# A change to a kernel

A Trainium2 kernel in Tile. Each change is traced through the code before it is run; then its result is given, and at the end why.

## The inputs

From the reference program:

~~~python
D_MODEL = 1024
BATCH = 1
SEQ = 256
DEPTH = 2
N_META = 16
N_A_LAYERS = DEPTH // 2
N_B_LAYERS = DEPTH - N_A_LAYERS
CONV_W = 3
N_HEADS = 8
QK_NOPE_DIM = 128
QK_ROPE_DIM = 64
V_DIM = 128
Q_RANK = 384
KV_RANK = 256
ROPE_THETA = 10000.0
Q_BLOCK = 128
N_GROUPS = 8
EXPERTS_PER_GROUP = 8
N_EXPERTS = N_GROUPS * EXPERTS_PER_GROUP
TOP_K_IN_GROUP = 2
D_EXPERT = 256
EXPERT_BLOCK = 128
NORM_EPS = 1e-6
MIX_WIDTH = 2 * D_MODEL
HEAD_DIM = 128
HGRN_WIDTH = MIX_WIDTH // 2
NSA_WIDTH = MIX_WIDTH - HGRN_WIDTH
HGRN_HEADS = HGRN_WIDTH // HEAD_DIM
NSA_HEADS = NSA_WIDTH // HEAD_DIM
NSA_KV_GROUPS = 2
NSA_HEADS_PER_GROUP = NSA_HEADS // NSA_KV_GROUPS
KV_WIDTH = NSA_KV_GROUPS * HEAD_DIM
N_BRANCHES = 3
HGRN_CHUNK = 64
CMP_BLOCK = 32
CMP_STRIDE = 16
SEL_BLOCK = 64
N_SELECT = 16
WINDOW = 512
ROPE_THETA_2 = 500000.0
ROT_DIM = HEAD_DIM // 4
FORCE_SCORE = 1e4
IN_COLS = sum(IN_SPLITS)
_drawn_inputs = setup_inputs
def setup_inputs(seed=0):
    out = dict(first_inputs(seed))
    for name, value in second_inputs(seed + 1).items():
        if name != "x":
            out[name + "_2"] = value
    return out
def setup_inputs(seed=0):
    import zlib
    import numpy as np
    out = dict(_drawn_inputs(seed))
    spreads = {}
    factors = {'kv_norm_g': 6.676,
     'ckv_norm_g': 6.503,
     'cq_norm_g': 8.0,
     'cmp_pos_k_2': 8.0,
     'cmp_b1_k_2': 64.0,
     'cmp_b1_v_2': 8.0}
    for name, (base, spread) in spreads.items():
        noise = np.random.default_rng([zlib.crc32(name.encode()), seed]).standard_normal(out[name].shape)
        drawn = base * np.exp(spread * noise) if base else spread * noise
        out[name] = __import__('jax').numpy.asarray(drawn.astype(out[name].dtype))
    for name, factor in factors.items():
        out[name] = (out[name] * factor).astype(out[name].dtype)
    return out
~~~

## The kernel

This version passes the check below. Parts that the changes do not touch are left out, as marked.

~~~python
from contextlib import ExitStack, contextmanager
from itertools import chain
import numpy as np
import concourse.bass as bass
import concourse.tile as tile
from concourse import mybir
from concourse.bass import ds
F32 = mybir.dt.float32
BF16 = mybir.dt.bfloat16
F32R = mybir.dt.float32r
I32 = mybir.dt.int32
U32 = mybir.dt.uint32
AF = mybir.ActivationFunctionType
ALU = mybir.AluOpType
AX = mybir.AxisListType
PSUM = bass.MemoryType.PSUM
D = 1024
KT = 8
S = 256
META = 16
T = META + S
TILES = ((0, 16), (16, 128), (144, 128))
NE = 64
FE = 256
CAP = 32
BIG = 512
MAXOV = 16
# ... lines 28 to 34 stand in the diff
OFF = {}
_o = 0
for _n, _w in SPLITS:
    OFF[_n] = _o
    _o += _w
def const_arrays():
    f = np.float32
    p = np.arange(128)
    c0, c1, c2 = {}, {}, {}
    c0["ident"] = np.eye(128)
    c0["ones"] = np.ones((128, 128))
    stack = np.zeros((128, CAP))
    stack[p, p % CAP] = 1
    c1["stack"] = stack
    c1["iota1"] = np.tile(np.arange(1, CAP + 1)[None], (128, 1))
    c1["emask"] = (p[:, None] // CAP == np.arange(4)[None])
    c1["pcol1"] = p[:, None] + np.ones((1, 1))
    c1["iota64"] = np.tile(np.arange(64)[None], (128, 1))
    c1["thr"] = np.tile(CAP * np.arange(1, 9)[None], (128, 1))
    ev, cv = np.meshgrid(np.arange(64), np.arange(1, 9), indexing="ij")
    c1["ovbase"] = np.tile((ev * BIG + cv * CAP).reshape(1, -1), (128, 1))
    c1["before"] = (p[:, None] < p[None, :])
    inv = f(10000.0) ** (-np.arange(0, 64, 2, dtype=f) / f(64))
    ang = (np.arange(T, dtype=f)[:, None] * inv[None, :]).astype(f)
    cos, sin = np.cos(ang).T, np.sin(ang).T
    c1["cosa"] = np.concatenate([cos, cos, cos, cos], 0)
    c1["sina"] = np.concatenate([-sin, sin, -sin, sin], 0)
    perm = np.zeros((128, 128))
    sw = (p // 64) * 64 + (p % 64 + 32) % 64
    perm[sw, p] = 1
    c1["perm"] = perm
    tri = np.where(p[None, :] <= p[:, None], 0.0, NEG)
    c1["mask"] = np.concatenate([np.zeros((128, T - 128)), tri], 1)
    stk = np.zeros((128, CAP))
    stk[p, p % CAP] = 1
    c2["stack"] = stk
    c2["mask"] = np.concatenate([np.zeros((128, 128)), tri], 1)
    n = np.arange(16)
    for b in range(2):
        c2[f"cm{b}"] = np.where((n[None, :] < 15) & (16 * n[None, :] + 31 <= p[:, None] + 128 * b), 0.0, NEG)
    c2["cval"] = np.stack([(p >= 31), np.ones(128)], 1)
    half = 16
    inv = f(500000.0) ** (f(-2.0) * np.arange(half, dtype=f) / f(32))
    for nm, pos in (("b", np.arange(S)), ("c", np.minimum(16 * n + 31, S - 1))):
        ang = (pos.astype(f)[:, None] * inv[None, :]).astype(f)
        cos, sin = np.cos(ang).T, np.sin(ang).T
        z = np.zeros((96, len(pos)))
        c2["cos" + nm] = np.concatenate([cos, cos, z + 1], 0)
        c2["sin" + nm] = np.concatenate([-sin, sin, z], 0)
    for L in LEVELS:
        t = p.reshape(-1, 2, L)[:, 1].reshape(1, 64)
# ... lines 86 to 100 left out
class Builder:
# ... lines 102 to 106 left out
    def wload(self, src, kt, cols):
        w = self.wp.tile([128, WSLOT], F32, name="w", tag="w")
# ... lines 109 to 111 left out
    def wload_flat(self, src):
        w = self.wp.tile([128, WSLOT], F32, name="w", tag="w")[:, :KT * 256]
        self.nc.sync.dma_start(out=w, in_=src)
        return w
    def wload_four(self, src):
        w = self.wp.tile([128, WSLOT], F32, name="w", tag="w")[:, :KT * 256]
        self.nc.sync.dma_start(out=w.rearrange("p (e k m) -> p e k m", e=4, k=2), in_=src)
        return w
    def half(self, name, dt=F32):
        if name in self.halves:
            return self.halves.pop(name)
        w = self.wp.tile([128, WSLOT], dt, name=name, tag="w")
        self.halves[name] = w[:, 1024:2048]
        return w[:, :1024]
    def slot(self, name, n=T, dt=F32):
        w = self.wp.tile([128, WSLOT], dt, name=name, tag="w")
        return w[:, :KT * n].rearrange("p (k t) -> p k t", k=KT)
# ... lines 129 to 132 left out
    def take(self):
# ... lines 134 to 136 left out
        self.ahead(self.depth)
        return w
    def make_plan(self):
# ... lines 140 to 145 left out
        def moe(layer, following):
# ... lines 147 to 169 left out
        moe(0, first_mla)
# ... lines 171 to 177 left out
        for half in range(2):
            for g in range(2):
                dense(a["w_o"][0, 512 * half:512 * half + 512], 512 * g, 512)
        moe(1, lambda: [dense(a["w_in_2"][0], OFF["hq"] + c, 256) for c in (0, 256)])
        for l in range(2):
# ... lines 183 to 190 left out
            for half in range(2):
                for g in range(4):
                    s = a["w_out_2"][l, 1024 * half:1024 * half + 1024]
# ... lines 194 to 196 left out
        self.depth = DEPTH['conv']
# ... lines 198 to 213 left out
    def banked(self, name, **tags):
        self.banks = tags
        return self.tc.tile_pool(name=name, bufs=1, space=PSUM)
# ... lines 217 to 245 left out
    def pair(self):
        return [self.wp.tile([128, WSLOT], F32R, name="w" + x, tag="w") for x in "hl"]
# ... lines 248 to 253 left out
    def split_rope(self, w, g):
        pair = [self.half("wk", F32R).rearrange("p (k j c) -> p k j c", k=KT, j=2) for _ in range(2)]
# ... lines 256 to 265 left out
    def split_x(self, name, src, n, g=None, new=None):
        l, h = self.slot(name, n, F32R), self.slot(name + "h", n, F32R)
# ... lines 268 to 333 left out
    def build(self):
        nc, tc, a = self.nc, self.tc, self.a
        with ExitStack() as st:
# ... lines 337 to 339 left out
            self.wp = st.enter_context(tc.tile_pool(name="wp", bufs=WBUFS))
            with ExitStack() as s1:
                self.start(st, s1)
                self.conv()
                self.dump("h1", self.hT)
                if self.stop == "conv":
                    return
                self.moe(0)
                self.dump("h2", self.hT)
                if self.stop == "moe0":
                    return
                self.mla()
                self.dump("h3", self.hT)
                if self.stop == "mla":
                    return
                self.moe(1)
                self.dump("h4", self.hT)
                if self.stop == "moe1":
                    return
            self.block2()
    def load_consts(self, pool, i):
        c = pool.tile([128, self.a[f"const{i}"].shape[1]], F32, name=f"const{i}")
        self.nc.sync.dma_start(out=c, in_=self.a[f"const{i}"])
        self.c.update({k: c[:, o:o + n] for k, (o, n) in self.lays[i].items()})
    def start(self, st, s1):
        nc, tc, a = self.nc, self.tc, self.a
        self.kp = kp = st.enter_context(tc.tile_pool(name="kp", bufs=1))
        self.cp = cp = s1.enter_context(tc.tile_pool(name="c1", bufs=1))
        self.c, self.vec = {}, {}
        self.mark("load")
        self.exp_ln()
        self.hT = self.slot("hT")
        with self.banked("ldp", mm=4) as self.pp:
            xs = []
            for i, (t0, n) in enumerate(TILES):
                x = self.half("x")
                nc.sync.dma_start(out=x[:n], in_=a["meta_tokens"] if i == 0 else a["x"][0, t0 - META:t0 - META + n])
                xs.append(x[:n])
                if i == 0:
                    self.load_consts(kp, 0)
            self.ident, self.ones = self.c["ident"], self.c["ones"]
            self.eps = kp.tile([128, 1], F32, name="eps")
            nc.vector.memset(self.eps, EPS)
            self.three = kp.tile([128, 1], F32, name="three")
            nc.vector.memset(self.three, 1.5)
            self.load_vectors(0, (
                ("mix", a["norm_mix_g"]), ("ffn", a["norm_ffn_g"]), ("conv", a["conv_w"][0, :, 0, :]),
                ("kv", a["kv_norm_g"]), ("fin", a["final_norm_g"]), ("ckv", a["ckv_norm_g"]), ("cq", a["cq_norm_g"])))
            self.ahead(self.depth)
            for k in range(KT):
                p = self.bank()
                for (t0, n), x in zip(TILES, xs):
                    nc.tensor.transpose(p[:, t0:t0 + n], x[:, 128 * k:128 * k + 128], self.ident[:n, :n])
# ... lines 393 to 399 stand in the diff
            L = v.shape[0] if len(v.shape) == 2 else 1
            n = int(np.prod(v.shape)) // 128
            rows = v.rearrange("(k p) -> k p" if len(v.shape) == 1 else "l (k p) -> (l k) p", p=128)
            nc.sync.dma_start(out=raw[o:o + n], in_=rows)
            for l in range(L):
                self.vec[name + (str(l) if len(v.shape) == 2 else "")] = cols[:, o + l * n // L:o + (l + 1) * n // L]
            o += n
        p = self.bank()
        nc.tensor.transpose(p[:, :o], raw[:o], self.ident[:o, :o])
        self.copy(cols[:, :o], p[:, :o])
    def start_more(self):
        nc, a, cp = self.nc, self.a, self.cp
        self.load_vectors(1, (
            ("pre", a["pre_norm_2"]), ("post", a["post_norm_2"]), ("lb", a["hgrn_lb_logits_2"]),
            ("out", a["hgrn_out_norm_2"]), ("b1k", a["cmp_b1_k_2"]), ("b1v", a["cmp_b1_v_2"])))
        self.gpk = []
        for l in range(2):
            self.gpk.append(cp.tile([128, KT], F32, name=f"gpk{l}"))
            nc.sync.dma_start(out=self.gpk[l], in_=a["norm_ffn_g"][l].rearrange("(p k) -> p k", k=KT))
        self.gg = self.kp.tile([128, KT], F32, name="gg")
        nc.vector.tensor_mul(self.gg, self.vec["fin"], self.vec["pre0"])
        self.lower_bounds(self.kp)
        self.load_consts(cp, 1)
        self.ones16 = cp.tile([128, 128], BF16, name="ones16")
        nc.gpsimd.tensor_copy(self.ones16, self.ones)
        self.before16 = cp.tile([128, 128], BF16, name="before16")
        nc.gpsimd.tensor_copy(self.before16, self.c["before"])
    def only2(self, hT):
        nc, tc = self.nc, self.tc
        with ExitStack() as st:
            self.make_plan()
            self.wp = st.enter_context(tc.tile_pool(name="wp", bufs=WBUFS))
            self.halves = {}
            with ExitStack() as s1:
                self.start(st, s1)
                with self.banked("ldp", mm=4) as self.pp:
                    self.start_more()
            self.ready = []
            self.plan_i = self.taken = 12 + 4 + 192 + 14 + 192
            nc.scalar.dma_start(out=self.hT, in_=hT)
            self.block2()
    def add_h(self, k, ps, t0=0):
        self.nc.vector.tensor_add(self.hT[:, k, t0:], self.hT[:, k, t0:], ps)
    def conv(self):
        nc, tc, a = self.nc, self.tc, self.a
        V = nc.vector
        self.mark("conv")
        with tc.tile_pool(name="cv", bufs=1) as cp, self.banked("cvp", mm=5, lg=1, tp=2) as self.pp:
            new = self.scratch(cp)[1]
            hn = self.split_x("hn", self.hT, T, self.vec["mix0"], new)
            self.presplit(2)
            cw = [self.vec[f"conv{s}"] for s in range(3)]
            r, r2 = [cp.tile([128, T], F32, name=nm) for nm in ("r", "r2")]
            yh, yl = self.slot("yh", T, F32R), self.slot("yl", T, F32R)
            for g in range(4):
                if g == 1:
                    self.start_more()
                cs = cp.tile([128, 2, T], F32, name="cs", bufs=2)
                z = cp.tile([128, 2, T + 2], F32, name="z", bufs=2)
# ... lines 459 to 490 left out
    def router(self, layer, new, lgt, tpt):
        nc, V, a = self.nc, self.nc.vector, self.a
        self.layer = layer
        self.tiles = TILES[layer:]
# ... lines 495 to 497 left out
        rt = self.cp.tile([128, KT, 72], F32, name="rt", tag="rt")
        nc.scalar.dma_start(out=rt[:, :, 0:8], in_=a["w_grp"][layer].rearrange("(k p) e -> p k e", p=128))
        nc.scalar.dma_start(out=rt[:, :, 8:72], in_=a["w_exp"][layer].rearrange("(k p) e -> p k e", p=128))
        with self.in_order(V, after=True):
            V.tensor_tensor(out=rt, in0=rt, in1=g[:, :, None].to_broadcast([128, KT, 72]), op=ALU.mult)
        self.hp = [[self.half("hp0" if n < 128 else "hp", F32R).rearrange("t (k p) -> t k p", k=KT) for _ in "hl"]
                   for _, n in self.tiles]
# ... lines 505 to 525 left out
        lgs = self.cp.tile([72, T], F32, name="lgs", tag="lgs")[:, :nT]
        self.copy(lgs, lg[:72, :nT], "a")
        pl = self.bank(tpt)
        self.L = self.cp.tile([128, 3, 72], F32, name="L", tag="L")
# ... lines 530 to 534 left out
        self.ssum = self.cp.tile([128, 3], F32, name="ssum", tag="ssum")
# ... lines 536 to 563 left out
        def tl(name, shape, dt=F32):
            p = mp if name in ("cm", "code", "counts", "wt", "g5") else rp
            return p.tile(shape, dt, name=name, tag=name)
# ... lines 567 to 574 left out
    def choose(self, mp, tl):
        nc, c = self.nc, self.c
        V = nc.vector
        tiles, b0, nt, nT = self.tiles, self.b0, len(self.tiles), self.nT
# ... lines 579 to 590 left out
        oh = tl("oh", [128, nt, 8])
        i64 = c["iota64"]
        V.tensor_tensor(out=oh, in0=i64[:, None, 0:8].to_broadcast([128, nt, 8]),
                        in1=gf.to_broadcast([128, nt, 8]), op=ALU.is_equal)
        tmp = tl("tmp8", [128, nt, 8, 8])
        V.tensor_tensor(out=tmp, in0=L[:, :, 8:72].rearrange("p i (g e) -> p i e g", g=8),
                        in1=oh[:, :, None, :].to_broadcast([128, nt, 8, 8]), op=ALU.mult)
# ... lines 598 to 630 left out
        tiles, nt, i64 = self.tiles, len(self.tiles), c["iota64"]
# ... lines 632 to 678 left out
    def overflow(self, mp, counts):
        nc, c = self.nc, self.c
        V = nc.vector
        big = self.slot("ovl", 256).rearrange("p k t -> p (k t)")
# ... lines 683 to 707 left out
    def gather(self, sel, nE, tag="pa", eng=None):
        M = CAP * nE
        xg = self.slot("xg", M)
        kb = 2 if nE > 1 else KT
        for k0 in range(0, KT, kb):
            self.gather2(xg, k0, kb, sel, M, tag, eng)
        return xg
    def gather2(self, xg, k0, kb, sel, M, tag, eng):
        p = self.bank(tag)
        for k in range(k0, k0 + kb):
            pairs = [(i, a) for i in range(len(self.tiles)) for a in range(2)]
            for i, a in pairs:
                self.mm(p[:, M * (k - k0):M * (k - k0) + M], self.hp[i][a][:, k], sel[:, i],
                        (i, a) == pairs[0], (i, a) == pairs[-1])
        for k in range(k0, k0 + kb):
            self.copy(xg[:, k], p[:, M * (k - k0):M * (k - k0) + M], eng, self.gpk[self.layer][:, k:k + 1])
    def enter(self, sel, take):
        xg, ws, pg = self.slot("xg", 8 * CAP), take(), self.bank("pg")
        for i in range(KT // 2 + 1):
            if i < KT // 2:
                self.gather2(xg, 2 * i, 2, sel, 8 * CAP, "pa", "a")
            for k in range(2):
                for e in range(4 if i else 0):
                    r = CAP * e
                    self.mm(pg[r:r + CAP, :256], xg[:, 2 * i - 2 + k, r:r + CAP], ws[i - 1][:, 512 * e + 256 * k:512 * e + 256 * k + 256],
                            i == 1 and k == 0, i == KT // 2 and k == 1)
        return xg, pg
    def gate_up(self, mp, xg, o, rcol, take, nE, pg=None):
        nc = self.nc
        M = CAP * nE
        first = int(pg is not None)
        pg = pg if first else self.bank("pg")
        for j in range(first, 2):
            ws = take()
            for k in range(KT):
                for e in range(nE):
                    r = CAP * e
                    self.mm(pg[r:r + CAP, 256 * j:256 * j + 256], xg[:, k, o + r:o + r + CAP], ws[e][:, 256 * k:256 * k + 256],
                            k == 0, k == KT - 1)
        sg = mp.tile([128, 256], F32, name="sg", tag="sg", bufs=2)
        nc.scalar.activation(out=sg[:M], in_=pg[:M, :256], func=AF.Silu, scale=rcol[:M])
        nc.vector.tensor_tensor(out=sg[:M], in0=sg[:M], in1=pg[:M, 256:], op=ALU.mult)
        return sg
    def down(self, mp, sg, selT, gcol, take, nE, by_expert=False):
        nc = self.nc
        M = CAP * nE
        pt = self.bank("pt")
        for c in range(2):
            nc.tensor.transpose(pt[:, M * c:M * c + M], sg[:M, 128 * c:128 * c + 128], self.ident[:M, :M])
        st = mp.tile([128, 2, 128], F32, name="st", tag="st", bufs=2)
        self.copy(st[:, :, :M], pt[:, :2 * M].rearrange("p (c m) -> p c m", c=2), "v")
        pd = [self.bank("pd") for _ in range(2)]
        ws = take()
        order = [(h, c, e) for h in range(2) for c in range(2) for e in range(nE)]
        if by_expert:
            order.sort(key=lambda x: x[2])
# ... lines 764 to 770 stand in the diff
            nc.vector.scalar_tensor_tensor(ol[:M, d], pd[h][:M], gcol[:M], oh[:M, d].bitcast(F32), op0=ALU.mult, op1=ALU.subtract)
        for k in range(KT):
            p = self.bank("pc")
            for a, o in enumerate((oh, ol)):
                self.mm(p[:, :self.nT], o[:M, 128 * k:128 * k + 128], selT, a == 0, a == 1)
            self.add_h(k, p[:, :self.nT], self.b0)
    def moe(self, layer):
        self.mark(f"route{layer}")
        self.depth = DEPTH["moe"] + layer
        self.ahead(self.depth)
        nc, tc, c = self.nc, self.tc, self.c
        V = nc.vector
        with tc.tile_pool(name="mo", bufs=1) as mp:
            NQ = NE // 4
            four = lambda: [self.take() for _ in range(4)]
            with ExitStack() as st:
                with tc.tile_pool(name="rt", bufs=1) as rp:
                    with self.banked("mop", mm=6, idle=1) as self.pp:
                        sel, weigh = self.route(mp, rp)
                    self.mark(f"experts{layer}")
                    self.pp = st.enter_context(self.banked("moq", pa=2, pg=1, pt=1, pd=2, pc=2))
                    self.depth = DEPTH["experts"]
                    with self.in_order(nc.tensor, after=True):
                        xg, pg = self.enter(sel, four)
                    with self.in_order(V, after=True):
                        code, counts = weigh()
                mq = st.enter_context(tc.tile_pool(name="me", bufs=1))
                with self.in_order(nc.scalar, V, after=True):
                    to = self.slots4(mq, sel, 0)
                for q in range(NQ):
                    last = q == NQ - 1
                    if last:
                        self.depth = DEPTH["over"]
                    with self.in_order(nc.scalar, V, after=True):
                        if q % 2 and not last:
                            sel = self.select(mp, (q + 1) // 2)
                        if not last:
                            nto = self.slots4(mq, sel, q + 1)
                        sg = self.gate_up(mq, xg, 128 * (q % 2), to[2], four, 4, None if q else pg)
                        if last:
                            self.exp_ln()
                        if q % 2 and not last:
                            xg = self.gather(sel, 8)
                        self.down(mq, sg, *to[:2], four, 4, last)
                        to = nto
                    if q == NQ - EARLY - 1:
# ... lines 817 to 828 stand in the diff
        p = self.bank("pt")
        for i, (t0, nt) in enumerate(self.tiles):
            o = t0 - self.b0
            nc.tensor.transpose(p[:m, o:o + nt], sel[:nt, i].bitcast(F32), self.ident[:nt, :nt])
        weigh(p[:m, T:T + cols])
        s = mp.tile([128, n], F32R, name="selT", bufs=2)
        self.copy(s[:m], p[:m, :n], "a")
        return s[:m], p[:m, T:T + cols]
    def slots4(self, mp, sel, q):
        V = self.nc.vector
        sel = sel[:, :, 128 * (q % 2):128 * (q % 2) + 128]
        def weigh(out):
            for i, (t0, n) in enumerate(self.tiles):
                self.mm(out, sel[:n, i].bitcast(F32), self.g5[:n, i, q], i == 0, i == len(self.tiles) - 1)
        s, w = self.to_slots(mp, sel, 128, weigh, 5)
        g = mp.tile([128, 6], F32, name="gcol", bufs=3)
        V.scalar_tensor_tensor(g[:, 2:6], w[:, 0:4], 1.0, self.c["emask"], op0=ALU.mult, op1=ALU.mult, accum_out=g[:, 0:1])
        V.tensor_copy(g[:, 1:2], w[:, 4:5])
        return s, g[:, 0:1], g[:, 1:2]
    def overflown(self, mp, layer, code, over):
        nc, tc, c = self.nc, self.tc, self.c
        V = nc.vector
# ... lines 851 to 857 stand in the diff
            sel = mp.tile([128, nt, CAP], F32R, name="selo")
            V.tensor_tensor(out=sel, in0=self.cm[:, :, 0:CAP], in1=self.cm[:, :, 0:CAP], op=ALU.not_equal)
            parts = [mp.tile([128, nt, CAP], F32, name=f"selo{j}") for j in (1, 2)]
            for i, (t0, m) in enumerate(self.tiles):
                for j, s in enumerate(parts):
                    V.tensor_scalar(s[:m, i], c["iota1"][:m], base[:m], code[:m, i, j:j + 1],
                                    op0=ALU.add, op1=ALU.is_equal)
                V.tensor_add(sel[:m, i], parts[0][:m, i], parts[1][:m, i])
            a = self.a
            names = iter(("w_gate", "w_up"))
            gu = lambda: [self.wload_flat(a[next(names)][layer, ds(e, 1)].rearrange("o (p k) m -> p (o k m)", p=128))]
            dn = lambda: [self.wload(a["w_down"][layer, ds(e, 1)].rearrange("o f d -> (o f) d"), 2, D)]
            def weigh(out):
                for i, (t0, m) in enumerate(self.tiles):
                    for j, s in enumerate(parts):
                        self.mm(out[:, 0:1], s[:m, i], self.wt[:m, i, j:j + 1], i == j == 0, i == nt - 1 and j == 1)
                for i, (t0, m) in enumerate(self.tiles):
                    self.mm(out[:, 1:2], sel[:m, i].bitcast(F32), self.wt[:m, i, 2:3], i == 0, i == nt - 1)
            selT, w = self.to_slots(mp, sel, CAP, weigh, 2)
            g = mp.tile([128, 2], F32, name="gcolo")
            V.tensor_copy(g[:CAP], w)
            sg = self.gate_up(mp, self.gather(sel, 1), 0, g[:, 1:2], gu, 1)
            self.down(mp, sg, selT, g[:, 0:1], dn, 1)
    def mla(self):
        nc, tc, c = self.nc, self.tc, self.c
        V = nc.vector
        self.mark("mla")
        self.depth = DEPTH["mla"]
        self.nscr = (1, 6)
        with tc.tile_pool(name="ml", bufs=1) as mp, self.banked("mlp", mm=2, A=3, T=2, O=1) as self.pp:
            new = self.scratch(mp)[1]
            with self.in_order(nc.scalar):
                hs = self.split_x("hs", self.hT, T)
                hterms = self.sumsq(new, self.hT, T)
            self.presplit(2)
            row = lambda nm: mp.tile([128, T], F32, name=nm)
            r, r2 = row("r"), row("r2")
            c128 = lambda m: slice(128 * m, 128 * m + 128)
            def latent(name, hl, K, cols, t0=0):
                h, l = hl[:, 0], hl[:, 1]
                n = T - t0
                terms, m = [], 0
                for cc in cols:
                    w = self.take_split()
                    for j in range(cc):
                        p = self.bank()
                        self.dense(p[:, :n], w, hs, c128(j), slice(t0, T))
                        self.split(p[:, :n], h[:, m], l[:, m])
                        sq = new("sq", [128, n])
                        nc.scalar.activation(out=sq, in_=p[:, :n], func=AF.Square)
                        terms.append(sq)
# ... lines 909 to 917 left out
            two = lambda name, K, n=T: self.slot(name, n, F32R)[:, :2 * K].rearrange("p (i k) t -> p i k t", i=2)
# ... lines 919 to 927 left out
            kn = self.slot("kn")
            v = [mp.tile([16, D], F32, name="v0")] + [self.half("v") for _ in range(2)]
            qn = self.slot("qn", S)
            qr = mp.tile([128, 4, S], F32, name="qr")
            oT = self.slot("oT", S, F32R)
            oh = self.slot("oh", S, F32R)
# ... lines 934 to 958 left out
            def wo(half):
                for c in range(2):
                    w = self.take_split()
                    for j in range(4):
                        p = self.bank()
                        self.dense(p[:, :S], w, [t[:, 4 * half:4 * half + 4] for t in (oh, oT)], c128(j))
# ... lines 965 to 994 left out
            def pv(h, sA, sB):
# ... lines 996 to 1000 left out
                nc.scalar.activation(out=oh[:, h], in_=po[:, :S], func=AF.Copy)
                V.tensor_tensor(out=oT[:, h], in0=po[:, :S], in1=oh[:, h].bitcast(F32), op=ALU.subtract)
            for g in (ukv(0), uq(0)):
                for _ in g:
# ... lines 1005 to 1007 left out
            step = lambda n: [next(fill, None) for _ in range(n)]
# ... lines 1009 to 1024 left out
            for _ in fill:
# ... lines 1026 to 1028 left out
            for _ in wo(1):
# ... lines 1030 to 1052 left out
    def act_tile(self, name):
        return self.slot(name, S)
# ... lines 1055 to 1072 left out
    def block2(self):
        nc, tc, a = self.nc, self.tc, self.a
        with ExitStack() as st:
            cp = self.bp = st.enter_context(tc.tile_pool(name="c2", bufs=1))
            self.load_consts(cp, 2)
# ... lines 1078 to 1080 left out
    def lower_bounds(self, cp):
        nc, V = self.nc, self.nc.vector
        t = lambda n: cp.tile([128, KT], F32, name=n)
# ... lines 1084 to 1107 left out
    def layer2(self, l):
        nc, tc, a, c = self.nc, self.tc, self.a, self.c
        V = nc.vector
        self.depth = DEPTH["b2"]
        with tc.tile_pool(name="b2", bufs=1) as mp, self.banked("b2p", mm=2, A=3, T=2, O=1) as self.pp:
# ... lines 1113 to 1133 left out
            else:
                x2 = self.x2
                xg, yg, yf, r = self.parted
                with self.in_order(nc.scalar):
                    self.presplit(1)
                    xl, xh = self.slot("xn", S, F32R), self.slot("xnh", S, F32R)
# ... lines 1140 to 1187 left out
            def run(*gens):
                for g in gens:
                    for _ in g:
                        pass
            def weave(main, fill, n=1):
                for _ in main:
                    for _ in range(n):
# ... lines 1195 to 1201 left out
            oh = self.act_tile("oh")
# ... lines 1203 to 1214 left out
            weave(self.hgrn(mp, 0, lf, kk, q, hi, oh, gout), fill)
# ... lines 1216 to 1222 left out
            kv4 = self.slot("kv4", 256)
# ... lines 1224 to 1252 left out
            def gates():
                with self.in_order(nc.scalar, V, after=True):
                    w = self.split(wng, *[mp.tile([128, KT, 24], F32R, name="wng" + x) for x in "hl"])
# ... lines 1256 to 1282 left out
            weave(self.hgrn(mp, 1, lf, kk, q, hi, oh, gout), fill)
# ... lines 1284 to 1290 left out
            def gate_h():
                zsh, zsl = self.slot("zsh", S, F32R), self.slot("zsl", S, F32R)
# ... lines 1293 to 1295 left out
                for k in range(KT):
                    V.tensor_mul(zh[:, k], zh[:, k], oh[:, k])
# ... lines 1298 to 1313 left out
            znh, znl = self.slot("znh", S, F32R), self.slot("znl", S, F32R)
# ... lines 1315 to 1332 left out
            grow = self.half("grow")
# ... lines 1334 to 1358 left out
                for b in range(2):
                    o = xt[:, b, 512 * h:512 * h + 512]
                    V.scalar_tensor_tensor(o, yt[:, b, 512 * h:512 * h + 512], r[:, b:b + 1], o, op0=ALU.mult, op1=ALU.add)
                    nc.sync.dma_start(out=self.out[128 * b:128 * b + 128, 512 * h:512 * h + 512], in_=o)
    def rope_b(self, mp, x, cos, sin, n, m):
        V = self.nc.vector
        t = self.scratch(mp)[0]("ropeb", [32, n, m])
        V.stream_shuffle(out=t, in_=x, mask=[(i + 16) % 32 for i in range(32)])
        V.tensor_tensor(out=t, in0=t, in1=sin, op=ALU.mult)
        V.tensor_tensor(out=x, in0=x, in1=cos, op=ALU.mult)
        V.tensor_add(x, x, t)
    def compress(self, mp, kv, cw):
        nc, V = self.nc, self.nc.vector
        pos, b1, w2 = cw
        p = self.bank()
        nc.tensor.transpose(p[:, :32], pos, self.ident[:32, :32])
        posT = mp.tile([128, 32], F32, name="posT", tag="posT", bufs=2)
        self.copy(posT, p[:, :32])
        F = self.half("F").rearrange("p (l g n) -> p l g n", l=32, g=2)
        V.memset(F[:, :, :, 15:], 0.0)
        for g in range(2):
            for h in range(2):
                win = kv[:, g, 16 * h:16 * h + 240].rearrange("p (n l) -> p l n", l=16)
                ls = slice(16 * h, 16 * h + 16)
                V.tensor_tensor(out=F[:, ls, g, :15], in0=win, in1=posT[:, ls, None].to_broadcast([128, 16, 15]), op=ALU.add)
        yield
        w1 = (self.take(), self.take())
        self.presplit(2)
        pp = self.bank()
        for l in range(32):
            j = l % 4
            self.mm(pp[32 * j:32 * j + 32, :128], F[:, l].rearrange("p g n -> p (g n)"), w1[l // 16][:, l % 16], l < 4, l >= 28)
        yield
        part = mp.tile([128, 128], F32, name="cpart", tag="cpart", bufs=2)
        self.copy(part, pp[:, :128])
        ps = self.bank()
        self.mm(ps[:, :32], part, self.c["stack"], True, True)
        nb = mp.tile([128, 1], F32, name="nb1", tag="nb1", bufs=2)
        V.tensor_scalar(nb, b1, -1.0, None, op0=ALU.mult)
        e = mp.tile([128, 32], F32, name="ce", tag="ce", bufs=2)
        nc.scalar.activation(out=e, in_=ps[:, :32], func=AF.Exp, scale=-1.0, bias=nb)
        V.tensor_scalar(e, e, 1.0, None, op0=ALU.add)
        V.reciprocal(out=e, in_=e)
        V.scalar_tensor_tensor(e, ps[:, :32], b1, e, op0=ALU.add, op1=ALU.mult)
        self.cmp_out = e
        yield
    def hgrn(self, mp, g, lf, kk, q, hi, z, gout):
        nc, V, c = self.nc, self.nc.vector, self.c
        tl = lambda n, sh, **k: mp.tile(sh, F32, name=n, tag=n, **k)
        hs = slice(4 * g, 4 * g + 4)
        kg, qg, lg = kk[:, hs], q[:, hs], lf[:, hs]
# ... lines 1410 to 1416 stand in the diff
        nc.scalar.activation(out=fl(K0), in_=fl(kg), func=AF.Exp, scale=-1.0)
        V.tensor_tensor(out=fl(kg), in0=fl(kg), in1=b, op=ALU.add)
        k1, b1 = fl(K1), b.rearrange("p (n u) -> p n u", u=2)
        V.tensor_tensor(out=k1[:, 0::2], in0=b1[:, :, 1], in1=fl(kg)[:, 0::2], op=ALU.subtract)
        nc.scalar.activation(out=k1[:, 0::2], in_=k1[:, 0::2], func=AF.Exp)
        nc.scalar.activation(out=k1[:, 1::2], in_=fl(K0)[:, 1::2], func=AF.Copy)
        for i, (ke, ko, qq) in enumerate(zip(blocks(K0), blocks(K1), blocks(qg))):
            p = self.bank("A")
            for h in range(4):
                for u, k in enumerate((ke, ko)):
                    self.mm(p[:, 128 * h + 64 * u:128 * h + 64 * u + 64], k[:, h], qq[:, h, u::2], True, True)
            V.tensor_tensor(out=AT[:, i], in0=p.rearrange("p (h u n) -> p h n u", h=4, u=2),
                            in1=c["lm1"].rearrange("p (n u) -> p n u", u=2)[:, None].to_broadcast([128, 4, 64, 2]), op=ALU.mult)
        def scale(L):
            E = self.half("qk")
            if L == 128:
                b4, c4, E4 = [x.rearrange("p (h c t) -> p h c t", h=4, c=4) for x in (b, fl(kg), E)]
                r01 = tl("r01", [128, 4, 1])
                V.tensor_add(r01, b4[:, :, 0, 63:64], b4[:, :, 1, 63:64])
                bc = lambda x: x.to_broadcast([128, 4, 64])
                V.tensor_tensor(out=E4[:, :, 0], in0=bc(r01), in1=c4[:, :, 0], op=ALU.subtract)
                V.tensor_tensor(out=E4[:, :, 1], in0=bc(b4[:, :, 1, 63:64]), in1=c4[:, :, 1], op=ALU.subtract)
                V.tensor_copy(E4[:, :, 2], b4[:, :, 2])
                V.tensor_tensor(out=E4[:, :, 3], in0=bc(b4[:, :, 2, 63:64]), in1=b4[:, :, 3], op=ALU.add)
            else:
                bl, cl, El = [x.rearrange("p (n u l) -> p n u l", u=2, l=L) for x in (b, fl(kg), E)]
                ref = bl[:, :, 0, L - 1:L].to_broadcast([128, 2 * S // L, L])
                V.tensor_tensor(out=El[:, :, 0], in0=ref, in1=cl[:, :, 0], op=ALU.subtract)
                if L == 64:
                    V.tensor_copy(El[:, :, 1], bl[:, :, 1])
                else:
                    V.tensor_tensor(out=El[:, :, 1], in0=bl[:, :, 1], in1=ref, op=ALU.subtract)
            nc.scalar.activation(out=E, in_=E, func=AF.Exp)
            v = lambda x: x.rearrange("p (n u l) -> p n u l", u=2, l=L)
            V.tensor_tensor(out=v(E)[:, :, 1], in0=v(fl(qg))[:, :, 1], in1=v(E)[:, :, 1], op=ALU.mult)
            return E.rearrange("p (h t) -> p h t", h=4)
        levels = (128,) + LEVELS
        nxt = scale(128)
        yield
        for L, L2 in zip(levels, levels[1:] + (None,)):
            QK, nxt = nxt, L2 and scale(L2)
            p = self.bank("A")
            if L == 128:
                for h in range(4):
                    self.mm(p[:, 128 * h:128 * h + 128], QK[:, h, 0:128], QK[:, h, 128:256], True, True)
                self.copy(AT[:, 2], p.rearrange("p (h t) -> p h t", h=4))
            else:
                for i, x in enumerate(blocks(QK)):
                    for h in range(4):
                        o = 256 * i + 64 * h
                        self.mm(p[:, o:o + 64], x[:, h], x[:, h].rearrange("p (n u l) -> p n u l", u=2, l=L)[:, :, 1], True, True)
                lm = c[f"lm{L}"].bitcast(I32).rearrange("p (n l) -> p n l", l=L)[:, None]
                V.copy_predicated(out=AT[:, 0:2].rearrange("p i h (n u l) -> p (i h) n u l", u=2, l=L)[:, :, :, 1],
                                  mask=lm.to_broadcast([128, 8, 64 // L, L]), data=p.rearrange("p (a n l) -> p a n l", a=8, l=L))
            yield
        for hp in range(2):
            po = self.bank("T")
            for j in range(2):
# ... lines 1475 to 1477 left out
                self.mm(o.rearrange("p (a t) -> p a t", a=2), hi[:, 0, vv], AT[:, 1:3, h], True, False)
                self.mm(o[:, 128:], hi[:, 1, vv], AT[:, 0, h], False, True)
# ... lines 1480 to 1494 left out
        tl = lambda n, sh, **k: mp.tile(sh, F32, name=n, tag=n, **k)
# ... lines 1496 to 1508 left out
                P = []
                for br, (s, m, n) in enumerate(((s1[:, :16], c[f"cm{b}"], 16), (s1[:, 16:16 + nk], mk, nk),
                                                (s2[:, :nk], mk, nk))):
                    t = tl(f"nt{br}{b}", [128, n], bufs=2) if br == 0 else small("nt", [128, n])
                    V.tensor_tensor_reduce(out=t, in0=s, in1=m, scale=-sc, scalar=3e38, op0=ALU.add, op1=ALU.min,
                                           accum_out=mx[:, b, br:br + 1])
                    nc.scalar.activation(out=t, in_=t, func=AF.Exp, scale=-1.0, bias=mx[:, b, br:br + 1],
                                         accum_out=sm[:, b, br:br + 1])
                    P.append(t)
                out.append(P)
            V.tensor_scalar(sm, sm, 1e-30, None, op0=ALU.max)
            V.reciprocal(out=sm, in_=sm)
            V.tensor_mul(sm, sm, ga[:, :, 3 * h:3 * h + 3])
            for b in range(2):
                for br in range(3):
                    self.copy(out[b][br], out[b][br], "v" if br == 2 else "a", sm[:, b, br:br + 1])
            return out
        def attend(h, Ps):
            g = h // 4
            pS, pW = self.bank("T"), self.bank("T")
            for b, P in enumerate(Ps):
                nc.tensor.transpose((pS, pW)[b][:16, 384:512], P[0], self.ident)
                for br, pt in ((1, pS), (2, pW)):
                    for j in range(b + 1):
                        nc.tensor.transpose(pt[:, 128 * b + 128 * j:128 * b + 128 * j + 128],
                                            P[br][:, 128 * j:128 * j + 128], self.ident)
            tc_, tS, tW = small("ntc", [16, S]), big("ntS", [128, 384]), big("ntW", [128, 384])
            self.copy(tS, pS[:, :384], "a")
            self.copy(tW, pW[:, :384], "a")
            for b, pt in enumerate((pS, pW)):
                self.copy(tc_[:, 128 * b:128 * b + 128], pt[:16, 384:512], "a")
            return tc_, tS, tW
        def pv(h, tc_, tS, tW):
            g = h // 4
            po = self.bank("O")
            vg = slice(128 * g, 128 * g + 128)
            self.mm(po[:, :S], vcmp[:, g], tc_, True, False)
            for v, t, last in ((vs, tS, False), (vw, tW, True)):
                self.mm(po[:, :S], v[:, 0, vg], t[:, :S], False, False)
                self.mm(po[:, 128:S], v[:, 1, vg], t[:, S:], False, last)
            self.copy(on[:, h], po[:, :S])
        pr = scores(0)
        yield
        for h in range(8):
            nxt = scores(h + 1) if h < 7 else None
            yield
            t = attend(h, pr)
            yield
            pv(h, *t)
            pr = nxt
ORDER2 = (("hq", 0, 512), ("hf", 0, 512), ("hf", 512, 512), ("hq", 512, 512), ("hi", 0, 1024), ("kc", 0, 256), ("vc", 0, 256),
# ... lines 1560 to 1566 stand in the diff
       'ckv_norm_g', 'w_ukv', 'w_dq', 'cq_norm_g', 'w_uq', 'w_o', 'w_grp', 'w_exp', 'w_gate', 'w_up', 'w_down',
       'final_norm_g', 'pre_norm_2', 'post_norm_2', 'w_in_2', 'hgrn_lb_logits_2', 'hgrn_out_norm_2',
       'cmp_pos_k_2', 'cmp_w1_k_2', 'cmp_b1_k_2', 'cmp_w2_k_2', 'cmp_pos_v_2', 'cmp_w1_v_2', 'cmp_b1_v_2',
       'cmp_w2_v_2', 'w_out_2']
def kernel(**inputs):
    import concourse.bacc as _bacc
    import concourse.tile as _tile
    from concourse.bass_utils import run_bass_kernel_spmd as _run
    tables = const_arrays()
    host = {n: np.ascontiguousarray(inputs[n]) for n in INS}
    host.update({f"const{i}": t for i, (t, _) in enumerate(tables)})
    nc = _bacc.Bacc("TRN2", target_bir_lowering=False, num_devices=1)
    arrays, aps = {}, {}
    for n, v in host.items():
        arrays[f"in_{n}_dram"] = v
        aps[n] = nc.dram_tensor(f"in_{n}_dram", v.shape, mybir.dt.from_np(v.dtype), kind="ExternalInput").ap()
    out = nc.dram_tensor("out_0_dram", (S, D), F32, kind="ExternalOutput").ap()
    with _tile.TileContext(nc) as tc:
        Builder(tc, aps, out, [lay for _, lay in tables]).build()
    r = _run(nc, [arrays], core_ids=[0])
    return np.asarray(r.results[0]["out_0_dram"]).reshape(1, S, D)
~~~

## The check

Each version is built for the chip and then run in the instruction-level simulator with its race detector on. The run must end, and the outputs must be finite and agree with the reference within bounds. A version can fail by a data race, a semaphore race, a deadlock, NaN or inf, wrong values, a read of memory that it has not written, or a refusal by the build. The simulator fills memory that was never written with NaN and refuses most reads of bytes that still belong to an earlier tile. Tile gives a tile its slot at its first write; tiles of one tag take their slots in the order in which the code first writes them, while other ready work may be reordered; a deadlock over slots is found when the kernel is built.

## Change 1, to the kernel above

~~~diff
--- before.py
+++ after.py
@@ -28,7 +28,7 @@
 EPS = 1e-6
 NEG = -1e30
 WSLOT = KT * T
-WBUFS = 20
+WBUFS = 19
 LEVELS = (64, 32, 16, 8, 4, 2)
 SPLITS = (("hq", 1024), ("hf", 1024), ("hi", 1024), ("hz", 1024), ("nq", 1024), ("kc", 256), ("vc", 256),
           ("ks", 256), ("vs", 256), ("kw", 256), ("vw", 256), ("ng", 24), ("nz", 1024))
@@ -393,7 +393,7 @@
                 self.copy(self.hT[:, k], p[:, :T])
     def load_vectors(self, i, table):
         nc = self.nc
-        raw = self.cp.tile([128, 128], F32, name="raw", tag="raw")
+        raw = self.cp.tile([128, 128], F32, name=f"raw{i}")
         cols = self.kp.tile([128, 128], F32, name=f"vec{i}")
         o = 0
         for name, v in table:
@@ -764,7 +764,10 @@
         for h, c, e in order:
             self.mm(pd[h][CAP * e:CAP * e + CAP], st[:, c, CAP * e:CAP * e + CAP], ws[e][:, c, 512 * h:512 * h + 512],
                     c == 0, c == 1)
-        oh, ol = [self.half("o" if nE > 1 else "o1", F32R) for _ in "hl"]
+        if nE > 1:
+            oh, ol = [self.half("o", F32R) for _ in "hl"]
+        else:
+            oh, ol = [self.slot("o1" + x, 128, F32R).rearrange("p k c -> p (k c)") for x in "hl"]
         for h in range(2):
             d = slice(512 * h, 512 * h + 512)
             nc.scalar.activation(out=oh[:M, d], in_=pd[h][:M], func=AF.Identity, scale=gcol[:M])
@@ -817,12 +820,9 @@
                         self.presplit(2)
                     if q == 1:
                         over = self.overflow(mq, counts)
-                    if q == NQ // 2 - 2:
-                        self.depth = DEPTH["mid"]
                     if q == NQ // 2 - 1:
                         self.mark(f"over{layer}")
                         self.overflown(mq, layer, code, over)
-                        self.depth = DEPTH["experts"]
                         self.mark(f"experts{layer}b")
     def to_slots(self, mp, sel, m, weigh, cols):
         nc, n = self.nc, self.nT
@@ -851,7 +851,7 @@
         cnt, ovb, ove = over
         nt = len(self.tiles)
         n = nc.values_load(cnt[0:1, 0:1], min_val=0, max_val=MAXOV)
-        with tc.For_i(0, n, 1) as it:
+        with tc.If(n > 0), tc.For_i(0, n, 1) as it:
             e = nc.sync.value_load(ove[0:1, ds(it, 1)], min_val=0, max_val=NE - 1)
             base = mp.tile([128, 1], F32, name="base")
             V.tensor_copy(base, ovb[:, ds(it, 1)])
@@ -1410,7 +1410,7 @@
         b = lg.rearrange("p h t -> p (h t)")
         for h in range(4):
             V.tensor_tensor_scan(out=lg[:, h], data0=c["reset"], data1=lg[:, h], initial=0.0, op0=ALU.mult, op1=ALU.add)
-        AT = self.wp.tile([128, WSLOT], F32, name="AT", tag="w")[:, :1536].rearrange("p (i h t) -> p i h t", i=3, h=4)
+        AT = tl("AT", [128, 3, 4, 128])
         blocks = lambda x: [x[:, :, 128:256], x[:, :, 0:128]]
         fl = lambda x: x.rearrange("p h t -> p (h t)")
         K0, K1 = [self.half("qk").rearrange("p (h t) -> p h t", h=4) for _ in range(2)]
@@ -1560,7 +1560,7 @@
           ("ks", 0, 256), ("cmpk", 0, 0), ("kw", 0, 256), ("vs", 0, 256), ("cmpv", 0, 0), ("vw", 0, 256),
           ("nq", 0, 1024), ("hz", 0, 1024), ("nz", 0, 1024))
 EARLY = 2
-DEPTH = {"conv": 5, "over": 7, "moe": 15, "experts": 8, "mid": 10, "mla": 3, "b2": 2}
+DEPTH = {"conv": 5, "over": 7, "moe": 14, "experts": 8, "mla": 3, "b2": 2}
 MANUAL = False
 MARKS = None
 INS = ['x', 'meta_tokens', 'norm_mix_g', 'norm_ffn_g', 'conv_w_in', 'conv_w', 'conv_w_out', 'kv_norm_g', 'w_dkv',
~~~

### Trace

1. Hunks in order.
 - `WBUFS = 19`: pool `wp`, tag `w`, one slot fewer.
 - `name=f"raw{i}"`: pool `c1`, two tags of 512 B per partition in place of one.
 - `down`: for `nE == 1`, `oh` and `ol` come from two whole `w` slots instead of two halves of one.
 - `moe`: `self.depth = DEPTH["mid"]` at q = 6 and the reset to `experts` at q = 7 are gone.
 - `overflown`: the loop is enclosed by `tc.If(n > 0)`.
 - `hgrn`: `AT` moves from tag `w` to tag `AT` of pool `b2`.
 - `DEPTH`: `moe` goes from 15 to 14 and `mid` is dropped.

2. Space. One `w` slot is `KT * T` = 2176 words, 8704 B per partition, and that is returned everywhere. `raw0` plus `raw1` adds 512 B while `c1` is open. `AT` adds 3·4·128·4 = 6144 B while `b2` is open. `c1` sits in `s1`, which closes before `block2`, so the two growths do not add up. Every phase ends below its former total, and nothing can run out of SBUF.

3. Is anything of `raw1` read unwritten? `load_vectors` fills `raw[o:o + n]` for each table row and the transpose reads `raw[:o]`. Those rows are exactly the ones the DMAs wrote. The separate name only removes a wait between the two calls.

4. Is a use of `"mid"` left behind? The only printed use, at q == `NQ // 2 - 2`, is deleted together with the key. The remaining printed keys (`conv`, `moe`, `experts`, `over`, `mla`, `b2`) are all present. The deleted reset needed the raise to matter, since `self.depth` is already `DEPTH["experts"]` from before the q loop.

5. Slots on entry to the experts, layer 0. `self.depth` is 14 + 0, so 14 weight tiles are ahead. `hT` holds 1. `hp` asks 2 halves under `"hp0"` (1 slot) and 4 under `"hp"` (2 slots), which makes 3. In `enter` the new `xg` needs 1 more, and it is needed before any of the 14 weights can be consumed, because the first `pg` matmul reads `xg`. The sum is 14 + 1 + 3 + 1 = 19, an exact fit. The four `take()` calls come first, but depth is then 8 and 13 to 10 tiles remain ready, so `ahead(8)` adds nothing, if it works as its name and argument say (its lines are left out).

6. Layer 1: depth 15, `self.tiles` is `TILES[1:]`, both of 128 rows, so `hp` is 4 halves in 2 slots. 15 + 1 + 2 + 1 = 19. This fits as well. The hidden middle of `router` may hold other `w` tiles for a while; its lines are left out.

7. Steady experts, q = 0, 1 and 8. Ready tiles are 8 and the group in hand 4; with `hT` 1, `hp` 3 and `xg` 1 that is 17. A later load can wait for gate or up weights whose matmuls depend only on tiles written earlier. At q = 1 the `gather(sel, 8)` writes the next `xg`; counting the old `xg` too, the live set needed is 1 + 3 + old `xg` 1 + new 1 + 8 = 14. `o` takes 1 for its two halves. `overflow` at q = 1 takes one slot, `"ovl"`. Nothing reaches 19 unavoidably.

8. The overflow at q = 7. Do two slots for `o1` block the loop? Live across it: `hT` 1, `hp` 3, the `xg` gathered at q = 7 for q = 8 and 9, and 8 ready weights, giving 13. Inside: `xg` 1, gate, up and down 3, `o1h` and `o1l` 2, giving 6. 13 + 6 = 19, even if nothing inside were released before the end of the body. With depth still at 10 it would have been 21, so removal of `mid` is what pays for this. Layer 1 needs 18. Loads in the loop use `wload_flat` and `wload` directly and do not pull from the plan.

9. Shapes of the new `o1`. `slot("o1h", 128, F32R)` gives `w[:, :1024]` as [128, 8, 128]; `"p k c -> p (k c)"` merges contiguous dimensions back to [128, 1024]. Writes cover `oh[:M, d]` for d = 0:512 and 512:1024 with M = 32, and the matmuls read `o[:M, 128 * k:...]` for k 0 to 7, ending at 1024. The dtype stays F32R and the bitcast is still applied to `oh`. No unwritten byte is read.

10. The `If`. `n` comes from `nc.values_load` with bounds 0 to MAXOV, loaded before the block, and the `For_i` already used it. Skipping at n = 0 does what zero trips did. Is something first written inside and read later? `base`, `selo`, `gcolo`, `sg`, `selT` and the slots stay within the body; outside, only the additions to `self.hT` matter, and those are right when absent. An `If` is scheduled as one unit, so the PSUM tiles of the body cannot interleave with q = 8. The halves dictionary gains no leftover: `"o1"` is no longer asked from it, so no half slot straddles the conditional.

11. End of the experts with one slot fewer and depth unchanged. After q = 13 `presplit(2)` holds, at two tiles per `pair()`, 4 slots. Then 1 + 3 + 1 + 8 + 4 = 17, plus `o` 1 = 18. At q = 15 the depth is 7. The lines of `presplit` are left out, so the 4 is a reading of `pair`.

12. Conv, without the `hp` of `router`: `hT` 1, `hn` 2, `yh`/`yl` 2, ready 5, pairs 4: 14. MLA: `hT` 1, `hs` 2, two latent slots as `two` suggests, `kn` 1, `v` 1, `qn`, `oT`, `oh` 3, ready 3, pairs 4: 17 with everything counted at once. Rope halves or hidden slots could add one or two, while `hs` ends before the last ones are needed. This is the least visible total.

13. `AT` in `hgrn`. `tl` makes an F32 tile of pool `b2` with the same index space as the old view: i 0 to 2, h 0 to 3, t 0 to 127. All three i are written by the mask multiply before `copy_predicated` touches `AT[:, 0:2]`, and `AT[:, 2]` is overwritten at L = 128 by `self.copy`. With one buffer, g = 1 waits until the matmuls of g = 0 on `AT[:, 1:3, h]` have read. The two `hgrn` calls are woven one after the other, so no cycle arises. In `b2` the lost `w` slot is matched by this removal; the `qk` halves keep their count of 9 per call, with the odd one carried to the next call as before.

14. Weighing. No race or unwritten read was found: ordering is Tile's in every touched place. The danger is a slot deadlock; the exact fits at `enter` (19) and in the overflow body (19) both close, the latter through the depth of 8 that the removed `mid` leaves. The riskiest new access is the write to `o1l`, closed by that sum. A residue remains in MLA and `presplit`, whose lines are partly missing. The forecast is that the version passes.

Verdict before the run: it passes the check (chance of passing: 83 in 100).

### Result

The version passed the check.

## Why change 1 passed

A near version deadlocked:

~~~text
DeadlockException: Deadlock detected!
Tile xg_3320 (needed by I-3267, BassTileLoopBlock from kernel.py::854) is waiting for a slot of tag 'w' of pool 'wp' (bufs=20); only 16 of that tag's slots are held (by hT_65, hp0_1089, hp_1090, hp_1091, w_3043, w_3045, w_3047, w_3081, w_3083, w_3085, w_3087, w_3192, w_3194, w_3196, w_3198, xg_3124), but this control-flow block can't start until as many are free as its body uses.
If the tiles on a line above must be live at the same time, raise bufs= for their tag or give some of them another tag.
  line 1584, in kernel: with _tile.TileContext(nc) as tc:
~~~

From that version to this one (the hunks that bear on the fault; 3 others are left out):

~~~diff
--- before.py
+++ after.py
@@ -29,5 +29,5 @@
 NEG = -1e30
 WSLOT = KT * T
-WBUFS = 20
+WBUFS = 19
 LEVELS = (64, 32, 16, 8, 4, 2)
 SPLITS = (("hq", 1024), ("hf", 1024), ("hi", 1024), ("hz", 1024), ("nq", 1024), ("kc", 256), ("vc", 256),
@@ -765,5 +765,8 @@
             self.mm(pd[h][CAP * e:CAP * e + CAP], st[:, c, CAP * e:CAP * e + CAP], ws[e][:, c, 512 * h:512 * h + 512],
                     c == 0, c == 1)
-        oh, ol = [self.half("o" if nE > 1 else "o1", F32R) for _ in "hl"]
+        if nE > 1:
+            oh, ol = [self.half("o", F32R) for _ in "hl"]
+        else:
+            oh, ol = [self.slot("o1" + x, 128, F32R).rearrange("p k c -> p (k c)") for x in "hl"]
         for h in range(2):
             d = slice(512 * h, 512 * h + 512)
@@ -818,10 +821,7 @@
                     if q == 1:
                         over = self.overflow(mq, counts)
-                    if q == NQ // 2 - 2:
-                        self.depth = DEPTH["mid"]
                     if q == NQ // 2 - 1:
                         self.mark(f"over{layer}")
                         self.overflown(mq, layer, code, over)
-                        self.depth = DEPTH["experts"]
                         self.mark(f"experts{layer}b")
     def to_slots(self, mp, sel, m, weigh, cols):
@@ -1561,5 +1561,5 @@
           ("nq", 0, 1024), ("hz", 0, 1024), ("nz", 0, 1024))
 EARLY = 2
-DEPTH = {"conv": 5, "over": 7, "moe": 15, "experts": 8, "mid": 11, "mla": 3, "b2": 2}
+DEPTH = {"conv": 5, "over": 7, "moe": 14, "experts": 8, "mla": 3, "b2": 2}
 MANUAL = False
 MARKS = None
~~~

The tightest new demand is the overflow body at q = 7. The rule is in the message: a control-flow block "can't start until as many are free as its body uses".

In the near version `DEPTH["mid"]` is 11. The message lists 16 slots held: `hT` 1, `hp0` and `hp` 3, `xg_3124` 1 and eleven `w` tiles. That leaves 4 of 20. The body writes `xg`, three weight tiles and one slot split into the two `o1` halves, 5 in all, and 16 + 5 = 21. The kernel before the change had `mid` at 10, so 15 + 5 = 20 fitted.

The version that passed has only 19 slots and a larger body, since `self.slot("o1" + x, 128, F32R)` takes two slots: `xg` 1, three weight tiles and `o1h` and `o1l` 2, so 1 + 3 + 2 = 6. It fits because the lines `if q == NQ // 2 - 2:` and `self.depth = DEPTH["mid"]` are gone. The depth stays at `DEPTH["experts"]`, 8, so 1 + 3 + 1 + 8 = 13 are held and 13 + 6 = 19. With 11 kept it would be 16 + 6 = 22 (not run). The entry to the experts is also exact: `"moe": 14` gives 14 + 1 + 3 + 1 = 19.

On a chip. No chip run of this version is shown, and a pass in the simulator leaves that open.

The trace in hindsight. The forecast was right. Step 8 decided it: 13 + 6 = 19, with the removal of `mid` as what pays for the second `o1` slot. Its 21 for a depth of 10 also recounts.

Step 13 is false in "All three i are written by the mask multiply": `blocks` returns two views, so the loop writes only i = 0 and 1. `AT[:, 2]` is written only by `self.copy` at L = 128.

Step 5's reading of `ahead` is supported by the eleven ready tiles at depth 11. Steps 11 and 12 rested on left-out lines of `presplit` and the MLA; the pass settles that no slot deadlock lies there.

To carry over. When a prefetch depth, the number of slots or the tiles of a loop body change in Tile, and the body uses no more tiles of the tag than `bufs`, add the slots held before the block to all those its body uses and that are not among them already, and compare the sum with `bufs`.
